# A change to a kernel

A Trainium2 kernel in Tile. Each change is traced through the code before it is run; then its result is given, and at the end why.

## The inputs

From the reference program:

~~~python
D_MODEL = 1024
BATCH = 1
SEQ = 512
DEPTH = 2
GRID_W = 64
CTX_LEN = 256
N_MIXERS = 2
NA_HEADS = 16
NA_HEAD_DIM = D_MODEL // NA_HEADS
NA_KH_MAX = 8
NA_KW = 16
NA_KB = 2 * NA_KW
NA_NCB = GRID_W // NA_KW
SG_CHUNK = 128
SG_HALF = 3 * D_MODEL
SG_GROUP_CH = 128
SG_GROUPS = SG_HALF // SG_GROUP_CH
MLP_HIDDEN = 4 * D_MODEL
N_ATTN_LAYERS = (DEPTH + N_MIXERS - 1) // N_MIXERS
N_SG_LAYERS = DEPTH // N_MIXERS
EPS = 1e-6
NEG_INF = -1e30
kernel_name = "hybrid_natten_gmlp_dit_prefix"
_drawn_inputs = setup_inputs
def setup_inputs(seed: int = 0) -> dict:
    key = jax.random.key(seed)
    ks = jax.random.split(key, 24)
    f32 = jnp.float32
    nrm = lambda k, shape, s: jax.random.normal(k, shape, f32) * s
    D = D_MODEL
    return {
        "x": nrm(ks[0], (BATCH, SEQ, D), 1.0),
        "c": nrm(ks[1], (BATCH, D), 1.0),
        "ctx": nrm(ks[2], (BATCH, CTX_LEN, D), 1.0),
        "c_ctx": nrm(ks[3], (D,), 1.0),
        "ada_w": nrm(ks[4], (DEPTH, D, 6 * D), 0.5 * D ** -0.5),
        "ada_b": nrm(ks[5], (DEPTH, 6 * D), 0.02),
        "norm1_g": 1.0 + nrm(ks[6], (DEPTH, D), 0.02),
        "norm2_g": 1.0 + nrm(ks[7], (DEPTH, D), 0.02),
        "mlp_w1": nrm(ks[8], (DEPTH, D, MLP_HIDDEN), D ** -0.5),
        "mlp_w2": nrm(ks[9], (DEPTH, MLP_HIDDEN, D), MLP_HIDDEN ** -0.5),
        "na_w_qkv": nrm(ks[10], (N_ATTN_LAYERS, D, 3 * D), D ** -0.5),
        "na_q_norm": 1.0 + nrm(ks[11], (N_ATTN_LAYERS, NA_HEAD_DIM), 0.02),
        "na_k_norm": 1.0 + nrm(ks[12], (N_ATTN_LAYERS, NA_HEAD_DIM), 0.02),
        "na_rpb": nrm(ks[13], (N_ATTN_LAYERS, NA_HEADS, 2 * NA_KH_MAX - 1, 2 * NA_KW - 1), 0.02),
        "na_w_o": nrm(ks[14], (N_ATTN_LAYERS, D, D), D ** -0.5),
        "sg_w_in": nrm(ks[15], (N_SG_LAYERS, D, 2 * SG_HALF), D ** -0.5),
        "sg_b_in": nrm(ks[16], (N_SG_LAYERS, 2 * SG_HALF), 0.02),
        "sg_ln_g": 1.0 + nrm(ks[17], (N_SG_LAYERS, SG_HALF), 0.02),
        "sg_ln_b": nrm(ks[18], (N_SG_LAYERS, SG_HALF), 0.02),
        "sg_w_s": nrm(ks[19], (N_SG_LAYERS, SG_GROUPS, SG_CHUNK, SG_CHUNK), SG_CHUNK ** -0.5),
        "sg_b_s": 1.0 + nrm(ks[20], (N_SG_LAYERS, SG_GROUPS, SG_CHUNK), 0.02),
        "sg_w_o": nrm(ks[21], (N_SG_LAYERS, SG_HALF, D), SG_HALF ** -0.5),
    }
def setup_inputs(seed=0):
    import zlib
    import numpy as np
    out = dict(_drawn_inputs(seed))
    spreads = {}
    factors = {'norm1_g': 8.0,
     'norm2_g': 4.423,
     'na_q_norm': 8.0,
     'na_k_norm': 8.0,
     'na_rpb': 26.619,
     'sg_b_in': 8.0,
     'sg_ln_g': 32.915,
     'sg_ln_b': 35.32,
     'sg_b_s': 34.1}
    for name, (base, spread) in spreads.items():
        noise = np.random.default_rng([zlib.crc32(name.encode()), seed]).standard_normal(out[name].shape)
        drawn = base * np.exp(spread * noise) if base else spread * noise
        out[name] = __import__('jax').numpy.asarray(drawn.astype(out[name].dtype))
    for name, factor in factors.items():
        out[name] = (out[name] * factor).astype(out[name].dtype)
    return out
~~~

## The kernel

This version passes the check below.

~~~python
from contextlib import ExitStack
import numpy as np
import concourse.bass as bass
import concourse.tile as tile
from concourse import mybir
from concourse.masks import make_identity
from concourse._compat import with_exitstack
F32 = mybir.dt.float32
F32R = mybir.dt.float32r
AF = mybir.ActivationFunctionType
ALU = mybir.AluOpType
AX = mybir.AxisListType
PSUM = bass.MemoryType.PSUM
P = 128
D = 1024
KC = D // P
T = 512
TC = 256
NPAIR = 8
HID = 4096
SGH = 3072
NG = 24
EPS = 1e-6
UNIT = 1536
KOFF = (0, 1, 3, 4)
COL_N1 = (0, 16)
COL_N2 = (8, 24)
COL_ADAB = 32
COL_BINU = 128
COL_CC = 152
NCOLS = 168
SECTIONS = [("qkv", NPAIR * KC, 384), ("o", KC * NPAIR, P),
            ("1a0", 128, P), ("2a0", 128, P), ("1a1", 128, P), ("2a1", 128, P),
            ("v", 6 * KC, 512),
            ("u0", 48, P), ("s0", 48, P), ("u1", 48, P), ("s1", 48, P),
            ("u2", 48, P), ("s2", 48, P), ("u3", 48, P), ("s3", 48, P),
            ("1b0", 128, P), ("2b0", 128, P), ("1b1", 128, P), ("2b1", 128, P)]
COLUMNS = sum(n * w for _, n, w in SECTIONS)
class Weights:
    def __init__(self, nc, raw_pool, pool, wall, ahead=2):
        self.nc, self.raw_pool, self.pool, self.ahead, self.wall = nc, raw_pool, pool, ahead, wall
        self.first, self.width = {}, {}
        c = 0
        for key, n, w in SECTIONS:
            self.first[key], self.width[key] = c, w
            c += n * w
        self.tiles = {}
        self.raw = {}
        self.loaded = self.done = 0
        self.more, self.parts = None, 4
    def load(self, unit, note=lambda i: None):
        while self.loaded <= min(unit, self.wall.shape[0] - 1):
            raw = self.raw_pool.tile([P, UNIT], F32, tag="raw", bufs=2, name="raw")
            note(self.nc.sync.dma_start(out=raw, in_=self.wall[self.loaded]))
            self.raw[self.loaded] = raw
            self.loaded += 1
    def casts(self, act, vec):
        self.load(self.done)
        raw = self.raw.pop(self.done)
        pool = self.more if self.more is not None and self.done % 4 == 3 else self.pool
        hi = pool.tile([P, UNIT], F32R, tag="whi", name="whi")
        lo = pool.tile([P, UNIT], F32R, tag="wlo", name="wlo")
        self.tiles[self.done] = (hi, lo)
        self.done += 1
        def part(c):
            cs = slice(c, c + UNIT // self.parts)
            act.copy(out=hi[:, cs], in_=raw[:, cs])
            vec.tensor_tensor(out=lo[:, cs], in0=raw[:, cs], in1=hi[:, cs], op=ALU.subtract)
        return [lambda c=c: part(c) for c in range(0, UNIT, UNIT // self.parts)]
    def upto(self, unit):
        while self.done <= min(unit, self.wall.shape[0] - 1):
            for part in self.casts(self.nc.scalar, self.nc.vector):
                part()
    def get(self, key, i):
        w = self.width[key]
        u, c = divmod(self.first[key] + i * w, UNIT)
        assert c + w <= UNIT
        self.upto(u + self.ahead - 1)
        hi, lo = self.tiles[u]
        return hi[:, c:c + w], lo[:, c:c + w]
@with_exitstack
def backbone_kernel(ctx: ExitStack, tc: tile.TileContext, x0T, xT, cols, ada0, ada1, qknorm, bias_t,
                    wall, wsT, bs, binv, lngb, out):
    nc = tc.nc
    vec, act, pe, pool = nc.vector, nc.scalar, nc.tensor, nc.gpsimd
    const = ctx.enter_context(tc.tile_pool(name="const", bufs=1))
    raw_pool = ctx.enter_context(tc.tile_pool(name="rawp", bufs=2))
    hp = ctx.enter_context(tc.tile_pool(name="hp", bufs=1))
    ps = ctx.enter_context(tc.tile_pool(name="ps", bufs=1, space=PSUM))
    def bank(tag, bufs):
        return ps.tile([P, 512], F32, tag=tag, bufs=bufs, name="ps_" + tag)
    def mm():
        return bank("mm", 3)
    W = Weights(nc, raw_pool, ctx.enter_context(tc.tile_pool(name="wa", bufs=3)), wall)
    ident = const.tile([P, P], F32, name="ident")
    make_identity(nc, ident)
    ones = const.tile([P, P], F32, name="ones")
    vec.memset(ones, 1.0)
    eps = const.tile([P, 1], F32, name="eps")
    vec.memset(eps, EPS)
    col = const.tile([P, NCOLS], F32, name="col")
    mod = const.tile([P, 96], F32, name="mod")
    modc = const.tile([P, 16], F32, name="modc")
    A1 = [const.tile([P, KC], F32, name=f"A1_{l}") for l in range(2)]
    A2 = [const.tile([P, KC], F32, name=f"A2_{l}") for l in range(2)]
    A1c = const.tile([P, KC], F32, name="A1c")
    def mcol(l, v, kc):
        i = (l * 6 + v) * KC + kc
        return mod[:, i:i + 1]
    def mvec(l, v):
        i = (l * 6 + v) * KC
        return mod[:, i:i + KC]
    h_hi = [hp.tile([P, T], F32R, tag=f"hh{k}", name=f"hh{k}") for k in range(KC)]
    h_lo = [hp.tile([P, T], F32R, tag=f"hl{k}", name=f"hl{k}") for k in range(KC)]
    class Norm:
        def __init__(self, sp):
            self.sp = sp
            self.acc = sp.tile([P, T], F32, tag="acc", name="acc")
        def add(self, k, xk, c0, c1, eng):
            a = self.acc[:, c0:c1]
            if k == 0:
                act.activation(out=a, in_=xk[:, c0:c1], func=AF.Square)
            else:
                sq = self.sp.tile([P, c1 - c0], F32, tag=f"sq{c1 - c0}", name="sq")
                act.activation(out=sq, in_=xk[:, c0:c1], func=AF.Square)
                eng.tensor_tensor(out=a, in0=a, in1=sq, op=ALU.add)
        def finish(self, c0, c1):
            w = c1 - c0
            sps = bank("s", 2)
            pe.matmul(sps[:, :w], lhsT=ones, rhs=self.acc[:, c0:c1], start=True, stop=True)
            r = self.sp.tile([P, T], F32, tag="rstd", name="rstd")[:, c0:c1]
            act.activation(out=r, in_=sps[:, :w], func=AF.Sqrt, scale=1.0 / D, bias=eps)
            vec.reciprocal(out=r, in_=r)
            return r
    def modulated(sp, x, r, c0, c1, A, shift, hi, lo):
        for k in range(KC):
            t = sp.tile([P, T // 2], F32, tag="nt", bufs=3, name="nt")
            xk, hk, lk = x[k][:, c0:c1], hi[k][:, c0:c1], lo[k][:, c0:c1]
            if k % 3 == 1:
                pool.tensor_tensor(out=t, in0=xk, in1=r, op=ALU.mult)
                act.activation(out=t, in_=t, func=AF.Identity, scale=A[:, k:k + 1], bias=shift(k))
                act.copy(out=hk, in_=t)
                vec.tensor_tensor(out=lk, in0=t, in1=hk, op=ALU.subtract)
            else:
                vec.scalar_tensor_tensor(out=t, in0=xk, scalar=A[:, k:k + 1], in1=r, op0=ALU.mult, op1=ALU.mult)
                act.activation(out=hk, in_=t, func=AF.Identity, bias=shift(k))
                vec.scalar_tensor_tensor(out=lk, in0=t, scalar=shift(k), in1=hk, op0=ALU.add, op1=ALU.subtract)
    in_order = tc.keep_in_program_order
    class InOrder:
        def __init__(self, engine):
            self.engine = engine
        def __getattr__(self, name):
            f = getattr(self.engine, name)
            return lambda *a, **k: in_order(f(*a, **k))
    HALVES = ((0, T // 2), (T // 2, T))
    def products(o, terms, start, stop, shared=False, eng=pe):
        n = len(terms) * 3
        i = 0
        for (ah, al), (bh, bl) in terms:
            for a, b in ((ah, bh), (ah, bl), (al, bh)):
                eng.matmul(o, lhsT=a, rhs=b, start=start and i == 0, stop=stop and i == n - 1,
                           skip_group_check=shared)
                i += 1
    def qkv_products(o, t, w, k, begin=True, shared=False, eng=pe):
        if t < 4:
            s = slice(t * P, (t + 1) * P)
            products(o[:, :384], [((h_hi[k][:, s], h_lo[k][:, s]), w)], begin and k == 0, k == KC - 1,
                     eng=eng)
        else:
            s = slice((t - 4) * P, (t - 3) * P)
            products(o[:, :256], [((hc_hi[k][:, s], hc_lo[k][:, s]), (w[0][:, P:], w[1][:, P:]))],
                     begin and k == 0, k == KC - 1, shared, eng)
    act.dma_start(out=col, in_=cols)
    cb_pool = ExitStack()
    cbp = cb_pool.enter_context(tc.tile_pool(name="cbp", bufs=1, side="right"))
    cb = cbp.tile([P, D], F32, name="cb")
    gain = const.tile([P, 2, 64], F32, name="gain")
    kgain = const.tile([P, 64], F32, name="kgain")
    hc_stack = ExitStack()
    hcp = hc_stack.enter_context(tc.tile_pool(name="hcp", bufs=1))
    hc_hi = [hcp.tile([P, TC], F32R, name=f"hch{k}") for k in range(KC)]
    hc_lo = [hcp.tile([P, TC], F32R, name=f"hcl{k}") for k in range(KC)]
    def gains(o, scale, n0):
        vec.scalar_tensor_tensor(out=o, in0=scale, scalar=1.0, in1=col[:, n0:n0 + KC],
                                 op0=ALU.add, op1=ALU.mult)
    pre_stack = ExitStack()
    pre = pre_stack.enter_context(tc.tile_pool(name="pre", bufs=1))
    cc = pre.tile([P, KC, 32], F32, name="cc")
    vec.memset(cc, 0.0)
    act.activation(out=cc[:, :, :2], in_=col[:, COL_CC:COL_CC + 16].rearrange("p (k i) -> p k i", i=2), func=AF.Silu)
    o0 = [mm(), mm(), mm(), bank("o", 1)]
    oc = bank("t", 2)
    o0 += [oc[:, :256], oc[:, 256:]]
    with pre_stack:
        x0l = pre.tile([P, KC, T], F32, name="x0l")
        x0c = pre.tile([P, KC, TC], F32, name="x0c")
        rl = pre.tile([P, T], F32, name="rl")
        rc = pre.tile([P, TC], F32, name="rc")
        junk = pre.tile([P, 1], F32, name="junk")
        x0 = [x0l[:, :, :TC], x0l[:, :, TC:], x0c]
        pe_, vec_, act_ = InOrder(pe), InOrder(vec), InOrder(act)
        def squares(i):
            sq = pre.tile([P, KC, TC], F32, tag="psq", bufs=2, name="psq")
            for ks in (slice(0, KC // 2), slice(KC // 2, KC)):
                act_.activation(out=sq[:, ks], in_=x0[i][:, ks], func=AF.Square)
            return sq
        def fold(sq):
            h = KC // 2
            vec_.tensor_tensor(out=sq[:, :h], in0=sq[:, :h], in1=sq[:, h:], op=ALU.add)
        def total(sq, n):
            sps = bank("s", 2)
            for k in range(n):
                pe_.matmul(sps[:, :TC], lhsT=ones, rhs=sq[:, k], start=k == 0, stop=k == n - 1)
            return sps[:, :TC]
        def root(total, rr):
            act_.activation(out=rr, in_=total, func=AF.Sqrt, scale=1.0 / D, bias=eps)
            vec_.reciprocal(out=rr, in_=rr)
        def ada_load(g):
            aw = []
            for k in range(0, KC, 4):
                a = pre.tile([P, 4, 2, 256], F32, tag="aw", bufs=6, name="aw")
                for j in range(4):
                    src = ada0[k + j].rearrange("p (s c) -> p s c", s=2)[:, :, g * 256:(g + 1) * 256]
                    in_order(nc.sync.dma_start(out=a[:, j], in_=src))
                aw.append(a)
            return aw
        def ada_rows(g, aw):
            r = bank("s", 2)
            for k in range(KC):
                for n in range(4):
                    ns = slice(32 * n, 32 * n + 32)
                    pe_.matmul(r[ns, :P], lhsT=cc[:, k], rhs=aw[k // 4][:, k % 4, n // 2, (n % 2) * P:(n % 2 + 1) * P],
                              start=k == 0, stop=k == KC - 1, tile_position=(0, 32 * n))
            row = pre.tile([P, P], F32, tag="row", bufs=2, name="row")
            act_.copy(out=row, in_=r[:, :P])
            return row
        def ada_cols(g, row):
            tp = bank("t", 2)
            pe_.transpose(tp[:, :P], row, ident)
            tpv = tp[:, :P].rearrange("p (s c i) -> p s c i", s=2, c=2)
            def two(ap):
                return ap.rearrange("p (s c) -> p s c", s=2)[:, :, 2 * g:2 * g + 2]
            gs = slice(2 * g, 2 * g + 2)
            for m, A, i in ((mod[:, 0:16], A1[0], 0), (modc, A1c, 1)):
                vec_.tensor_tensor(out=two(m), in0=tpv[:, :, :, i], in1=two(col[:, COL_ADAB:COL_ADAB + 16]), op=ALU.add)
                vec_.scalar_tensor_tensor(out=A[:, gs], in0=m[:, KC + 2 * g:KC + 2 * g + 2], scalar=1.0,
                                         in1=col[:, COL_N1[0] + 2 * g:COL_N1[0] + 2 * g + 2],
                                         op0=ALU.add, op1=ALU.mult)
        lat = (x0l, rl, h_hi, h_lo, A1[0], mod)
        con = (x0c, rc, hc_hi, hc_lo, A1c, modc)
        def chunks(g, tokens, first=(), then=()):
            xs, rr, hi, lo, A, B = tokens
            ks = (2 * g, 2 * g + 1)
            ts = [pre.tile([P, T], F32, tag="h32", bufs=3, name="h32")[:, :rr.shape[-1]] for k in ks]
            for step in first:
                step()
            for k, t in zip(ks, ts):
                vec_.scalar_tensor_tensor(out=t, in0=xs[:, k], scalar=A[:, k:k + 1], in1=rr, op0=ALU.mult, op1=ALU.mult)
                act_.activation(out=hi[k], in_=t, func=AF.Identity, bias=B[:, k:k + 1])
            for k, t in zip(ks, ts):
                vec_.scalar_tensor_tensor(out=lo[k], in0=t, scalar=B[:, k:k + 1], in1=hi[k], op0=ALU.add, op1=ALU.subtract)
            for step in then:
                step()
        def lat_products(k, ts=range(4)):
            for t in ts:
                qkv_products(o0[t], t, W.get("qkv", k), k, eng=pe_)
        def con_products(g):
            for k in (2 * g, 2 * g + 1):
                for t in (4, 5):
                    qkv_products(o0[t], t, W.get("qkv", k), k, begin=t != 5, shared=True, eng=pe_)
        W.ahead = 1
        act_.activation(out=junk, in_=eps, func=AF.Sqrt)
        in_order(nc.sync.dma_start(out=x0[0], in_=x0T[0]))
        in_order(nc.sync.dma_start(out=x0[1], in_=x0T[1]))
        aw = [ada_load(0)]
        W.load(0, in_order)
        aw.append(ada_load(1))
        in_order(nc.sync.dma_start(out=x0[2], in_=x0T[2]))
        W.load(1, in_order)
        aw.append(ada_load(2))
        aw.append(ada_load(3))
        for n in range(2):
            o = bank("s", 2)
            for i in range(4):
                pe_.matmul(o[:, i * P:(i + 1) * P], lhsT=cc[:, 4 * n + i, 0:1].broadcast_to([P, P]), rhs=ident,
                           start=True, stop=True)
            act_.copy(out=cb[:, n * 512:(n + 1) * 512], in_=o)
        sa = squares(0)
        ta = total(sa, KC)
        sb = squares(1)
        fold(sb)
        tb = total(sb, KC // 2)
        root(ta, rl[:, :TC])
        root(tb, rl[:, TC:])
        row = ada_rows(0, aw[0])
        cast = W.casts(act_, vec_)
        cast[0]()
        ada_cols(0, row)
        chunks(0, lat, (), cast[1:])
        sc = squares(2)
        fold(sc)
        lat_products(0)
        row = ada_rows(1, aw[1])
        lat_products(1, range(2))
        ada_cols(1, row)
        lat_products(1, range(2, 4))
        chunks(1, lat)
        tc_ = total(sc, KC // 2)
        root(tc_, rc)
        cast = W.casts(act_, vec_)
        for step in cast:
            step()
        lat_products(2)
        chunks(0, con)
        row = ada_rows(2, aw[2])
        lat_products(3, range(2))
        ada_cols(2, row)
        lat_products(3, range(2, 4))
        chunks(1, con)
        con_products(0)
        chunks(2, lat)
        con_products(1)
        lat_products(4)
        row = ada_rows(3, aw[3])
        chunks(2, con)
        lat_products(5, range(2))
        ada_cols(3, row)
        lat_products(5, range(2, 4))
        con_products(2)
        chunks(3, lat)
        lat_products(6)
        for step in W.casts(act_, vec_):
            step()
        lat_products(7)
        chunks(3, con)
        con_products(3)
        for step in W.casts(act_, vec_):
            step()
        W.ahead = 2
        act.dma_start(out=gain[:, 0], in_=qknorm[0].partition_broadcast(P))
        act.dma_start(out=gain[:, 1], in_=qknorm[0].partition_broadcast(P))
        act.dma_start(out=kgain, in_=qknorm[1].partition_broadcast(P))
        vec.tensor_scalar(out=kgain, in0=kgain, scalar1=0.125, scalar2=None, op0=ALU.mult)
        vec.tensor_tensor(out=gain, in0=gain, in1=kgain.unsqueeze(1).broadcast_to([P, 2, 64]), op=ALU.mult)
    ap_stack = ExitStack()
    otp = ap_stack.enter_context(tc.tile_pool(name="otp", bufs=1, side="right", reuse_waits="tile"))
    OT = [otp.tile([P, T], F32, tag=f"ot{p}", name=f"ot{p}") for p in range(NPAIR - 1)]
    at_stack = ExitStack()
    aq = at_stack.enter_context(tc.tile_pool(name="aq", bufs=1, reuse_waits="tile"))
    at = at_stack.enter_context(tc.tile_pool(name="at", bufs=1, reuse_waits="tile"))
    def ada_block(i):
        idx = 16 + i
        a = cbp.tile([P, D], F32, tag="adaraw", name="adaraw")
        nc.sync.dma_start(out=a, in_=ada1[i])
        vec.tensor_tensor_reduce(out=a, in0=a, in1=cb, scale=1.0, scalar=0.0, op0=ALU.mult, op1=ALU.add,
                                 accum_out=mod[:, idx:idx + 1])
        if idx % KC == KC - 1:
            s = idx - KC + 1
            vec.tensor_tensor(out=mod[:, s:s + KC], in0=mod[:, s:s + KC],
                              in1=col[:, COL_ADAB + s:COL_ADAB + s + KC], op=ALU.add)
            l, v = divmod(idx // KC, 6)
            if v == 1:
                gains(A1[l], mvec(l, 1), COL_N1[l])
            if v == 4:
                gains(A2[l], mvec(l, 4), COL_N2[l])
    NPB = 8
    NV = [3, 3, 3, 3, 3, 3]
    vv = [[at.tile([P, 256], F32R, name=f"vv{b}_{t}") for b in range(NV[t])] for t in range(6)]
    pbuf = [at.tile([P, 640], F32, name=f"pb{i}") for i in range(NPB)]
    for b in pbuf:
        pool.memset(b.rearrange("p (s k) -> p s k", s=2)[:, :, :64], 0.0)
    bt = at.tile([P, 5, 256], F32, name="bt")
    pool.memset(bt[:, 4], 0.0)
    pairs = {}
    pe_ = InOrder(pe)
    RAW_BUFS = (2, 1, 2)
    def evict(p, t, o):
        st = pairs.setdefault(p, {"raw": {}})
        if "ss" not in st:
            st["ss"] = aq.tile([P, 20], F32, tag="ss", bufs=2, name="ss")
        n, s0 = (256, t * 4) if t < 4 else (128, 16 + (t - 4) * 2)
        i = t // 2
        if i not in st["raw"]:
            st["raw"][i] = aq.tile([P, 2, n], F32, tag=f"raw{i}", bufs=RAW_BUFS[i], name=f"raw{i}")
        sq = aq.tile([P, 256], F32, tag="sqa", bufs=2, name="sqa")
        act.activation(out=sq[:, :n], in_=o[:, :n], func=AF.Square)
        act.copy(out=st["raw"][i][:, t % 2], in_=o[:, :n])
        ov = o[:, n:n + 128].rearrange("p (h d) -> p h d", h=2)
        vx = vv[t][p % NV[t]].rearrange("p (x d) -> p x d", d=64)
        vhv, vlv = vx[:, 0:4:3], vx[:, 1:3]
        act.copy(out=vhv, in_=ov)
        vec.tensor_tensor(out=vlv, in0=ov, in1=vhv, op=ALU.subtract)
        last = vec.reduce_sum(st["ss"][:, s0:s0 + n // 64], sq[:, :n].rearrange("p (h d) -> p h d", d=64),
                              axis=AX.X)
        if p > 0 and t < 4 and 4 * (p - 1) + t < 24:
            with tc.issue_after(last.ins):
                ada_block(4 * (p - 1) + t)
    def a_steps(p, ts):
        open_ = {}
        def step(t, k):
            if k == 0:
                open_[t] = mm()
            qkv_products(open_[t], t, W.get("qkv", p * KC + k), k, eng=pe_)
            if k == KC - 1:
                evict(p, t, open_[t])
        return [lambda t=t, k=k: step(t, k) for t in ts for k in range(KC)]
    def f_steps(p):
        def norm():
            st = pairs[p]
            ss, raw = st["ss"], st["raw"]
            act.activation(out=ss, in_=ss, func=AF.Sqrt, scale=1.0 / 64, bias=eps)
            vec.reciprocal(out=ss, in_=ss)
            for i, n in ((2, 4), (0, 8), (1, 8)):
                rv = raw[i].rearrange("p t (h d) -> p (t h) d", d=64)
                vec.tensor_tensor(out=rv, in0=rv, in1=ss[:, 8 * i:8 * i + n].unsqueeze(2).broadcast_to([P, n, 64]),
                                  op=ALU.mult)
            for r in (raw[0], raw[1]):
                pool.tensor_tensor(out=r[:, :, :P], in0=r[:, :, :P],
                                   in1=gain.rearrange("p h d -> p (h d)").unsqueeze(1).broadcast_to([P, 2, P]),
                                   op=ALU.mult)
        def split(srcs):
            tb = bank("t", 2)
            n = len(srcs) * P
            for i, s in enumerate(srcs):
                pe_.transpose(tb[:, i * P:(i + 1) * P], s, ident)
            hi = aq.tile([P, T], F32R, tag="th", bufs=2, name="th")[:, :n]
            lo = aq.tile([P, T], F32R, tag="tl", bufs=2, name="tl")[:, :n]
            act.copy(out=hi, in_=tb[:, :n])
            vec.tensor_tensor(out=lo, in0=tb[:, :n], in1=hi, op=ALU.subtract)
            return hi, lo
        def keys(context):
            if context:
                pairs[p]["qk"] = [[aq.tile([P, n], F32R, tag=f"{w}_{h}", name=f"{w}_{h}") for h in range(2)]
                                  for w, n in (("q1", T), ("q2", T), ("kk", 960))]
            raw, kk = pairs[p]["raw"], pairs[p]["qk"][2]
            cs = slice(T, T + TC) if context else slice(0, T)
            hi, lo = split([raw[2][:, t, :] for t in range(2)] if context else
                           [raw[t // 2][:, t % 2, P:] for t in range(4)])
            for h in range(2):
                s = slice(64 * h, 64 * h + 64)
                nc.sync.dma_start(out=kk[h][:64, cs].bitcast(F32), in_=hi[s].bitcast(F32))
                nc.sync.dma_start(out=kk[h][64:, cs].bitcast(F32), in_=lo[s].bitcast(F32))
        def queries():
            raw, (q1, q2, _) = pairs[p]["raw"], pairs[p]["qk"]
            hi, lo = split([raw[t // 2][:, t % 2, :P] for t in range(4)])
            for h in range(2):
                s = slice(64 * h, 64 * h + 64)
                nc.sync.dma_start(out=q1[h][:64].bitcast(F32), in_=hi[s].bitcast(F32))
                nc.sync.dma_start(out=q1[h][64:].bitcast(F32), in_=lo[s].bitcast(F32))
                nc.sync.dma_start(out=q2[h][:64].bitcast(F32), in_=lo[s].bitcast(F32))
                nc.sync.dma_start(out=q2[h][64:].bitcast(F32), in_=hi[s].bitcast(F32))
        return [norm, lambda: keys(True), lambda: keys(False), queries]
    def both(kk, j):
        a = 64 * KOFF[j]
        if a == 0:
            return kk[:, :T + TC].rearrange("p (s k) -> p s k", k=256)[:, 0:3:2]
        return kk[:, a:a + 2 * (T - a)].rearrange("p (s k) -> p s k", s=2)[:, :, :256]
    def s_steps(n):
        p, h = divmod(n, 2)
        sm = []
        def step(j):
            q1, q2, kk = (a[h] for a in pairs[p]["qk"])
            if j == 0:
                nc.sync.dma_start(out=bt[:, :4], in_=bias_t[n])
                sm.append(at.tile([P, 3, 4], F32, tag="sm", bufs=2, name="sm"))
            m = sm[0]
            pb = pbuf[(4 * n + j) % NPB].rearrange("p (s k) -> p s k", s=2)[:, :, 64:]
            s = bank("s", 2)
            js = slice(j * P, (j + 1) * P)
            keys = both(kk, j)
            pe_.matmul(s, lhsT=q1[:, js], rhs=keys, start=True, stop=False)
            pe_.matmul(s, lhsT=q2[:, js], rhs=keys, start=False, stop=True)
            jc = slice(j, j + 1)
            vec.tensor_tensor_reduce(out=pb, in0=s.rearrange("p (s k) -> p s k", s=2), in1=bt[:, j:5:4 - j], scale=-1.0,
                                     scalar=3e38, op0=ALU.add, op1=ALU.min, accum_out=m[:, 0, jc])
            act.activation(out=pb, in_=pb, func=AF.Exp, scale=-1.0, bias=m[:, 0, jc], accum_out=m[:, 1, jc])
            if j == 3:
                vec.reciprocal(out=m[:, 2], in_=m[:, 1])
                for i in range(4):
                    pb = pbuf[(4 * n + i) % NPB]
                    pool.tensor_scalar(out=pb[:, 64:], in0=pb[:, 64:], scalar1=m[:, 2, i:i + 1], scalar2=0.0,
                                       op0=ALU.mult, op1=ALU.add)
        return [lambda j=j: step(j) for j in range(4)]
    KEY_TILES = ((4, [(j, 384) for j in range(4)]), (5, [(j, 512) for j in range(4)]),
                 (0, [(0, 64), (1, 0)]), (1, [(0, 192), (1, 128), (2, 0)]),
                 (2, [(1, 256), (2, 128), (3, 64)]), (3, [(2, 256), (3, 192)]))
    oh, ol = h_hi, h_lo
    def rowmajor(ap):
        return ap.rearrange("p (r g c) -> p g r c", r=8, g=8)
    def v_steps(n):
        p, h = divmod(n, 2)
        vs = slice(128 * h, 128 * h + 128)
        split, o = {}, []
        def turn(i):
            kt, blocks = KEY_TILES[i]
            tb = bank("t", 2)
            cs = slice(blocks[0][0] * P, (blocks[-1][0] + 1) * P)
            for j, c0 in blocks:
                pe_.transpose(tb[:, j * P:(j + 1) * P], pbuf[(4 * n + j) % NPB][:, c0:c0 + P], ident)
            ph = at.tile([P, T], F32R, tag="ph", bufs=2, name="ph")
            pl = at.tile([P, T], F32R, tag="pl", bufs=2, name="pl")
            act.copy(out=ph[:, cs], in_=tb[:, cs])
            vec.tensor_tensor(out=pl[:, cs], in0=tb[:, cs], in1=ph[:, cs], op=ALU.subtract)
            split[i] = ph[:, cs], pl[:, cs], cs
        def multiply(i):
            if i == 0:
                o.append(bank("o", 1))
            kt = KEY_TILES[i][0]
            ph, pl, cs = split[i]
            for a, part in enumerate((ph, pl)):
                pe_.matmul(o[0][:, cs], lhsT=vv[kt][p % NV[kt]][:, vs], rhs=part, start=i == 0 and a == 0,
                           stop=i == 5 and a == 1)
        def grid(ap):
            return ap.rearrange("p (g r c) -> p g r c", g=8, r=8)
        def finish():
            main, other = slice(64 * h, 64 * h + 64), slice(64 - 64 * h, 128 - 64 * h)
            side = at.tile([P, T], F32, tag="side", bufs=1, name="side")[main]
            act.copy(out=side, in_=o[0][other])
            if p < NPAIR - 1:
                vec.tensor_tensor(out=rowmajor(OT[p][main]), in0=grid(o[0][main]), in1=grid(side), op=ALU.add)
            else:
                vec.tensor_tensor(out=side, in0=o[0][main], in1=side, op=ALU.add)
                act.copy(out=rowmajor(oh[p][main]), in_=grid(side))
                vec.tensor_tensor(out=rowmajor(ol[p][main]), in0=grid(side), in1=rowmajor(oh[p][main]), op=ALU.subtract)
        def step(i):
            if i > 1:
                multiply(i - 2)
            if i < 6:
                turn(i)
            if i == 7:
                finish()
        return [lambda i=i: step(i) for i in range(8)]
    def weave(main, fill):
        for i, e in enumerate(main):
            e()
            for f in fill[i * len(fill) // len(main):(i + 1) * len(fill) // len(main)]:
                f()
    def order(names, **steps):
        return [steps[n[0]][int(n[1:])] for n in names.split() if int(n[1:]) < len(steps[n[0]])]
    def o_halves(k):
        act.copy(out=oh[k], in_=OT[k])
        vec.tensor_tensor(out=ol[k], in0=OT[k], in1=oh[k], op=ALU.subtract)
    o_open = {}
    def o_steps(ms, ks):
        def step(m, k):
            if k == 0:
                o_open[m] = mm() if m < 3 else bank("s", 2)
            products(o_open[m], [(W.get("o", m * NPAIR + k), (oh[k], ol[k]))], k == 0, k == NPAIR - 1, eng=pe_)
        return [lambda m=m, k=k: step(m, k) for k in ks for m in ms]
    for t in range(6):
        evict(0, t, o0[t])
    f = f_steps(0)
    f[0]()
    a = a_steps(1, (0, 1, 4))
    weave([lambda: None, f[1], f[2], f[3]], a[:12] + a[12:])
    for p in range(NPAIR):
        s = s_steps(2 * p)
        v = v_steps(2 * p - 1) if p else []
        if p + 1 < NPAIR:
            fill = a_steps(p + 1, (5, 2, 3))
        else:
            fill = o_steps(range(3), range(2, 5))
        weave(order("s0 v0 v1 s1 v2 s2 v3 v4 s3 v5 v6 v7", s=s, v=v), fill)
        s = s_steps(2 * p + 1)
        v = v_steps(2 * p)
        if p + 1 < NPAIR:
            f = f_steps(p + 1)
            if p + 2 < NPAIR:
                fill = a_steps(p + 2, (0, 1, 4))
            else:
                for k in range(6):
                    o_halves(k)
                fill = o_steps(range(3), range(2))
            weave(order("f0 s0 v0 v1 s1 f1 v2 s2 v3 f2 v4 s3 v5 f3 v6 v7", s=s, v=v, f=f), fill)
        else:
            o_halves(6)
            weave(order("s0 s1 v0 v1 s2 s3 v2 v3 v4 v5 v6 v7", s=s, v=v), o_steps(range(3), range(5, 7)))
    W.ahead = 1
    weave(v_steps(2 * NPAIR - 1), o_steps((3,), range(7)))
    for f in o_steps(range(4), (7,)):
        f()
    W.ahead = 2
    at_stack.close()
    hc_stack.close()
    W.more = ctx.enter_context(tc.tile_pool(name="wb", bufs=1, reuse_waits="tile"))
    banks = [3]
    def mm():
        i = banks[0] % 6
        banks[0] += 1
        return bank(*(("mm", 3), ("mm", 3), ("mm", 3), ("t", 2), ("t", 2), ("o", 1))[i])
    xp = ctx.enter_context(tc.tile_pool(name="xp", bufs=1, reuse_waits="tile"))
    xall = xp.tile([P, KC, T], F32, name="xall")
    for i in range(2):
        ks = slice(i * KC // 2, (i + 1) * KC // 2)
        nc.sync.dma_start(out=xall[:, ks], in_=xT[:, ks])
    x = [xall[:, k] for k in range(KC)]
    def normed(nm, A, shift):
        def go(c0, c1):
            r = nm.finish(c0, c1)
            modulated(xp, x, r, c0, c1, A, shift, h_hi, h_lo)
        return go
    def residual(sec, K, hi, lo, gate, opened=(), tail=0, nm=None, then=None, dst=None):
        def wts(m):
            return [W.get(sec, m * K + k) for k in range(K)]
        def update(m, o, c0, c1, eng):
            vec.scalar_tensor_tensor(out=x[m][:, c0:c1], in0=o[:, c0:c1], scalar=gate(m), in1=x[m][:, c0:c1],
                                     op0=ALU.mult, op1=ALU.add)
            if nm is not None:
                nm.add(m, x[m], c0, c1, eng)
            if dst is not None:
                act.dma_start(out=dst[m][:, c0:c1], in_=x[m][:, c0:c1])
        for m in opened:
            update(m, opened[m], 0, T, pool)
        for m in range(len(opened), KC - tail):
            o = mm()
            w = wts(m)
            products(o, [(w[k], (hi[k], lo[k])) for k in range(K)], True, True)
            update(m, o, 0, T, pool)
        if tail:
            ms = range(KC - tail, KC)
            w = {m: wts(m) for m in ms}
            o = {m: mm() for m in ms}
            for c0, c1 in HALVES:
                for m in ms:
                    products(o[m][:, c0:c1], [(w[m][k], (hi[k][:, c0:c1], lo[k][:, c0:c1])) for k in range(K)],
                             True, True)
                    update(m, o[m], c0, c1, vec)
                if then is not None:
                    then(c0, c1)
    nm = Norm(xp)
    residual("o", NPAIR, oh, ol, lambda m: mcol(0, 2, m), o_open, tail=3, nm=nm,
             then=normed(nm, A2[0], lambda k: mcol(0, 3, k)))
    ap_stack.close()
    def mlp(l, s, ada_from, ada_to, nm, then, dst):
        with tc.tile_pool(name=f"mlp{l}", bufs=1, reuse_waits="tile") as sp:
            nxt = ada_from
            for half in range(2):
                hh, hl = [], []
                sec = f"1{s}{half}"
                def hidden(m, o):
                    r = sp.tile([P, T], F32, tag="relu", bufs=2, name="relu")
                    act.activation(out=r, in_=o, func=AF.Relu)
                    vec.scalar_tensor_tensor(out=r, in0=o, scalar=0.0, in1=r, op0=ALU.max, op1=ALU.mult)
                    a = sp.tile([P, T], F32R, tag=f"mh{m}", name=f"mh{m}")
                    b = sp.tile([P, T], F32R, tag=f"ml{m}", name=f"ml{m}")
                    act.copy(out=a, in_=r)
                    last = vec.tensor_tensor(out=b, in0=r, in1=a, op=ALU.subtract)
                    hh.append(a), hl.append(b)
                    return last
                lead = 4 if half == 0 else 0
                w = [[W.get(sec, m * KC + k) for k in range(KC)] for m in range(lead)]
                o = [mm() for m in range(lead)]
                if lead:
                    for c0, c1 in HALVES:
                        for k in range(KC):
                            for m in range(lead):
                                products(o[m][:, c0:c1], [(w[m][k], (h_hi[k][:, c0:c1], h_lo[k][:, c0:c1]))],
                                         k == 0, k == KC - 1)
                for m in range(16):
                    if m < lead:
                        om = o[m]
                    else:
                        wm = [W.get(sec, m * KC + k) for k in range(KC)]
                        om = mm()
                        products(om, [(wm[k], (h_hi[k], h_lo[k])) for k in range(KC)], True, True)
                    last = hidden(m, om)
                    for _ in range(2):
                        if nxt < ada_to:
                            with tc.issue_after(last.ins):
                                ada_block(nxt)
                            nxt += 1
                fin = half == 1
                residual(f"2{s}{half}", 16, hh, hl, lambda m: mcol(l, 5, m), tail=2 if fin else 0,
                         nm=nm if fin else None, then=then if fin else None, dst=dst if fin else None)
    nm = Norm(xp)
    mlp(0, "a", 24, 80, nm, normed(nm, A1[1], lambda k: mcol(1, 0, k)), None)
    cb_pool.close()
    with tc.tile_pool(name="sg", bufs=1, reuse_waits="tile") as sp:
        v = sp.tile([P, 4, SGH], F32, name="v")
        stats = [sp.tile([P, 6, 6], F32, name=f"st{n}") for n in range(4)]
        mv = sp.tile([P, 4, 2], F32, name="mv")
        rs = sp.tile([P, 4], F32, name="rs")
        for b in range(6):
            w = [W.get("v", b * KC + k) for k in range(KC)]
            bb = sp.tile([P, 512], F32, tag="bc", bufs=2, name="bc")
            act.dma_start(out=bb, in_=binv[b].partition_broadcast(P))
            for n in range(4):
                ns = slice(n * P, (n + 1) * P)
                o = mm()
                products(o, [((h_hi[k][:, ns], h_lo[k][:, ns]), w[k]) for k in range(KC)], True, True)
                vs = v[:, n, b * 512:(b + 1) * 512]
                vec.tensor_tensor(out=vs, in0=o, in1=bb, op=ALU.add)
                act.activation(out=vs, in_=vs, func=AF.Gelu)
                vec.bn_stats(out=stats[n][:, b], in_=vs)
        for n in range(4):
            vec.bn_aggr(out=mv[:, n], in_=stats[n])
        act.activation(out=rs, in_=mv[:, :, 1], func=AF.Sqrt, bias=eps)
        vec.reciprocal(out=rs, in_=rs)
        nmr = sp.tile([P, 4], F32, name="nmr")
        vec.scalar_tensor_tensor(out=nmr, in0=mv[:, :, 0], scalar=-1.0, in1=rs, op0=ALU.mult, op1=ALU.mult)
        def layer_norm(b):
            gl = sp.tile([P, 512], F32, tag="bc", bufs=2, name="bc")
            act.dma_start(out=gl, in_=lngb[b].partition_broadcast(P))
            gb, lb = gl[:, :256], gl[:, 256:]
            vs = v[:, :, b * 256:(b + 1) * 256]
            for n in range(4):
                act.activation(out=vs[:, n], in_=vs[:, n], func=AF.Identity, scale=rs[:, n:n + 1],
                               bias=nmr[:, n:n + 1])
            vec.tensor_tensor(out=vs, in0=vs, in1=gb.unsqueeze(1).broadcast_to([P, 4, 256]), op=ALU.mult)
            (vec if b == 0 else pool).tensor_tensor(out=vs, in0=vs, in1=lb.unsqueeze(1).broadcast_to([P, 4, 256]), op=ALU.add)
        layer_norm(0)
        nm = Norm(xp)
        for part in range(4):
            gh, gl = [], []
            for i in range(6):
                g = part * 6 + i
                if g % 2 == 0 and g < NG - 2:
                    layer_norm(g // 2 + 1)
                bsb = sp.tile([P, P], F32, tag="bsb", bufs=2, name="bsb")
                act.dma_start(out=bsb, in_=bs[g].partition_broadcast(P))
                ws = sp.tile([P, P], F32, tag="ws", bufs=2, name="ws")
                act.dma_start(out=ws, in_=wsT[g])
                o = mm()
                w = [W.get(f"u{part}", i * KC + k) for k in range(KC)]
                products(o, [(w[k], (h_hi[k], h_lo[k])) for k in range(KC)], True, True)
                u = sp.tile([P, T], F32, tag="u", bufs=3, name="u")
                act.activation(out=u, in_=o, func=AF.Gelu, bias=col[:, COL_BINU + g:COL_BINU + g + 1])
                s = bank("s", 2)
                for n in range(4):
                    pe.matmul(s[:, n * P:(n + 1) * P], lhsT=v[:, n, g * P:(g + 1) * P], rhs=ws,
                              start=True, stop=True)
                gt = sp.tile([P, T], F32, tag="gt", bufs=1, name="gt")
                vec.tensor_tensor(out=gt.rearrange("p (n t) -> p n t", n=4),
                                  in0=s.rearrange("p (n t) -> p n t", n=4),
                                  in1=bsb.unsqueeze(1).broadcast_to([P, 4, P]), op=ALU.add)
                vec.tensor_tensor(out=u, in0=u, in1=gt, op=ALU.mult)
                a = sp.tile([P, T], F32R, tag=f"gh{i}", name=f"gh{i}")
                b = sp.tile([P, T], F32R, tag=f"gl{i}", name=f"gl{i}")
                act.copy(out=a, in_=u)
                vec.tensor_tensor(out=b, in0=u, in1=a, op=ALU.subtract)
                gh.append(a), gl.append(b)
            fin = part == 3
            residual(f"s{part}", 6, gh, gl, lambda m: mcol(1, 2, m), tail=5 if fin else 0,
                     nm=nm if fin else None,
                     then=normed(nm, A2[1], lambda k: mcol(1, 3, k)) if fin else None)
    mlp(1, "b", 80, 80, None, None, out)
def _token_order():
    t = np.arange(T).reshape(8, 8, 8)
    return t.transpose(1, 0, 2).reshape(-1)
def _stationary(w):
    k, m = w.shape
    return w.reshape(k // P, P, m // P, P).transpose(2, 0, 1, 3).reshape(-1, P, P)
def _wall(f):
    p = {"qkv": f["na_w_qkv"][0].reshape(KC, P, 3, NPAIR, P).transpose(3, 0, 1, 2, 4).reshape(-1, P, 384),
         "o": _stationary(f["na_w_o"][0])}
    for l, s in ((0, "a"), (1, "b")):
        for h in range(2):
            cut = slice(h * HID // 2, (h + 1) * HID // 2)
            p[f"1{s}{h}"] = _stationary(f["mlp_w1"][l][:, cut])
            p[f"2{s}{h}"] = _stationary(f["mlp_w2"][l][cut])
    win = f["sg_w_in"][0]
    p["v"] = win[:, SGH:].reshape(KC, P, 6, 512).transpose(2, 0, 1, 3).reshape(-1, P, 512)
    for t in range(4):
        cut = slice(t * SGH // 4, (t + 1) * SGH // 4)
        p[f"u{t}"] = _stationary(win[:, cut])
        p[f"s{t}"] = _stationary(f["sg_w_o"][0][cut])
    flat = np.concatenate([p[k].transpose(1, 0, 2).reshape(P, -1) for k, _, _ in SECTIONS], 1)
    pad = -COLUMNS % UNIT
    flat = np.concatenate([flat, np.zeros((P, pad), flat.dtype)], 1)
    return flat.reshape(P, -1, UNIT).transpose(1, 0, 2)
def _bias(rpb):
    j = np.arange(4)[:, None, None]
    qt = np.arange(P)[None, :, None]
    kt = np.arange(256)[None, None, :]
    qcol = 16 * j + 8 * (qt // 64) + qt % 8
    qrow = (qt // 8) % 8
    kcol = 8 * (np.array(KOFF)[:, None, None] + kt // 64) + kt % 8
    krow = (kt // 8) % 8
    w0 = np.clip(qcol - 8, 0, 48)
    valid = (kcol >= w0) & (kcol < w0 + 16)
    rr = np.broadcast_to(krow - qrow + 7, valid.shape)
    cr = np.clip(kcol - qcol + 15, 0, 30)
    b = rpb[:, rr, cr]
    b = np.where(valid[None], b, np.float32(-1e30)).astype(rpb.dtype, copy=False)
    return b.transpose(0, 2, 1, 3)
def _arrange(i):
    f = {k: np.asarray(v) for k, v in i.items()}
    order = _token_order()
    a = {}
    xk = f["x"][0].T.reshape(KC, P, T)
    a["xT"] = xk.transpose(1, 0, 2)
    x0 = xk[:, :, order]
    a["ctxT"] = f["ctx"][0].T.reshape(KC, P, TC)
    a["x0T"] = np.stack([v.transpose(1, 0, 2) for v in (x0[:, :, :TC], x0[:, :, TC:], a.pop("ctxT"))], 0)
    def colv(v):
        return v.reshape(-1, P).T
    a["cols"] = np.concatenate(
        [colv(f["norm1_g"][0]), colv(f["norm2_g"][0]), colv(f["norm1_g"][1]), colv(f["norm2_g"][1]),
         colv(f["ada_b"].reshape(-1)), colv(f["sg_b_in"][0, :SGH]),
         np.stack([colv(f["c"][0]), colv(f["c_ctx"])], -1).reshape(P, 16)], 1)
    a["ada0"] = f["ada_w"][0, :, :2 * D].reshape(KC, P, 2 * D)
    rest = np.concatenate([f["ada_w"][0, :, 2 * D:], f["ada_w"][1]], 1)
    a["ada1"] = rest.T.reshape(-1, P, D)
    a["qknorm"] = np.concatenate([f["na_q_norm"], f["na_k_norm"]], 0)
    a["bias_t"] = _bias(f["na_rpb"][0])
    a["wall"] = _wall(f)
    a["wsT"] = f["sg_w_s"][0].transpose(0, 2, 1)
    a["bs"] = f["sg_b_s"][0]
    a["binv"] = f["sg_b_in"][0, SGH:].reshape(6, 512)
    a["lngb"] = np.concatenate([f["sg_ln_g"][0].reshape(12, 256), f["sg_ln_b"][0].reshape(12, 256)], 1)
    return {k: np.ascontiguousarray(v) for k, v in a.items()}
_ORDER = ["x0T", "xT", "cols", "ada0", "ada1", "qknorm", "bias_t", "wall", "wsT", "bs", "binv", "lngb"]
def kernel(**inputs):
    import concourse.bacc as _bacc
    from concourse.bass_utils import run_bass_kernel_spmd as _run
    arrays = _arrange(inputs)
    nc = _bacc.Bacc("TRN2", target_bir_lowering=False, num_devices=1)
    args = [nc.dram_tensor(k, arrays[k].shape, mybir.dt.from_np(arrays[k].dtype), kind="ExternalInput").ap()
            for k in _ORDER]
    args.append(nc.dram_tensor("out", (KC, P, T), F32, kind="ExternalOutput").ap())
    with tile.TileContext(nc) as tc:
        backbone_kernel(tc, *args)
    r = _run(nc, [arrays], core_ids=[0])
    got = np.asarray(r.results[0]["out"]).reshape(D, T)
    return np.ascontiguousarray(got.T)[None]
~~~

## The check

Each version is built for the chip and then run in the instruction-level simulator with its race detector on. The run must end, and the outputs must be finite and agree with the reference within bounds. A version can fail by a data race, a semaphore race, a deadlock, NaN or inf, wrong values, a read of memory that it has not written, or a refusal by the build. The simulator fills memory that was never written with NaN and refuses most reads of bytes that still belong to an earlier tile. Tile gives a tile its slot at its first write; tiles of one tag take their slots in the order in which the code first writes them, while other ready work may be reordered; a deadlock over slots is found when the kernel is built. The race detector takes semaphore waits and drains, with what follows from them, as order. Queue order serves between TensorE's matmuls and transposes, except in the row-tile case below; on another engine it does not order a compute instruction's write after an earlier compute instruction's read, whatever the distance. It also counts as data races, when nothing orders them, two engines on one PSUM bank and 32-partition quadrant, reads included; two matmuls from different row tiles of one tiling mode into one bank and quadrant; and two Pool instructions in which different Q7 cores both read or both write the same 16 partitions, the cores being counted from each operand's start partition. A wait on an engine's compute instruction covers its earlier compute instructions. Most reads of SBUF or PSUM bytes last written under another tensor's name are refused, padding included.

## Change 1, to the kernel above

~~~diff
--- before.py
+++ after.py
@@ -371,8 +371,9 @@
         pool.memset(b.rearrange("p (s k) -> p s k", s=2)[:, :, :64], 0.0)
     bt = at.tile([P, 5, 256], F32, name="bt")
     pool.memset(bt[:, 4], 0.0)
+    ADA = (0, 6, 3, 3, 3, 3, 3, 3, 0, 0, 0, 0)
     pairs = {}
-    pe_ = InOrder(pe)
+    pe_ = pe
     RAW_BUFS = (2, 1, 2)
     def evict(p, t, o):
         st = pairs.setdefault(p, {"raw": {}})
@@ -392,9 +393,9 @@
         vec.tensor_tensor(out=vlv, in0=ov, in1=vhv, op=ALU.subtract)
         last = vec.reduce_sum(st["ss"][:, s0:s0 + n // 64], sq[:, :n].rearrange("p (h d) -> p h d", d=64),
                               axis=AX.X)
-        if p > 0 and t < 4 and 4 * (p - 1) + t < 24:
+        if t < ADA[p]:
             with tc.issue_after(last.ins):
-                ada_block(4 * (p - 1) + t)
+                ada_block(sum(ADA[:p]) + t)
     def a_steps(p, ts):
         open_ = {}
         def step(t, k):
@@ -473,10 +474,13 @@
             jc = slice(j, j + 1)
             vec.tensor_tensor_reduce(out=pb, in0=s.rearrange("p (s k) -> p s k", s=2), in1=bt[:, j:5:4 - j], scale=-1.0,
                                      scalar=3e38, op0=ALU.add, op1=ALU.min, accum_out=m[:, 0, jc])
-            act.activation(out=pb, in_=pb, func=AF.Exp, scale=-1.0, bias=m[:, 0, jc], accum_out=m[:, 1, jc])
-            if j == 3:
-                vec.reciprocal(out=m[:, 2], in_=m[:, 1])
-                for i in range(4):
+            last = act.activation(out=pb, in_=pb, func=AF.Exp, scale=-1.0, bias=m[:, 0, jc], accum_out=m[:, 1, jc])
+            if p >= NPAIR - 2 and j < ADA[n - 4]:
+                with tc.issue_after(last.ins):
+                    ada_block(sum(ADA[:n - 4]) + j)
+            if j % 2:
+                vec.reciprocal(out=m[:, 2, j - 1:j + 1], in_=m[:, 1, j - 1:j + 1])
+                for i in (j - 1, j):
                     pb = pbuf[(4 * n + i) % NPB]
                     pool.tensor_scalar(out=pb[:, 64:], in0=pb[:, 64:], scalar1=m[:, 2, i:i + 1], scalar2=0.0,
                                        op0=ALU.mult, op1=ALU.add)
@@ -535,8 +539,6 @@
             e()
             for f in fill[i * len(fill) // len(main):(i + 1) * len(fill) // len(main)]:
                 f()
-    def order(names, **steps):
-        return [steps[n[0]][int(n[1:])] for n in names.split() if int(n[1:]) < len(steps[n[0]])]
     def o_halves(k):
         act.copy(out=oh[k], in_=OT[k])
         vec.tensor_tensor(out=ol[k], in0=OT[k], in1=oh[k], op=ALU.subtract)
@@ -560,7 +562,7 @@
             fill = a_steps(p + 1, (5, 2, 3))
         else:
             fill = o_steps(range(3), range(2, 5))
-        weave(order("s0 v0 v1 s1 v2 s2 v3 v4 s3 v5 v6 v7", s=s, v=v), fill)
+        weave(v[:2] + s[:2] + v[2:3] + s[2:] + v[3:], fill)
         s = s_steps(2 * p + 1)
         v = v_steps(2 * p)
         if p + 1 < NPAIR:
@@ -571,10 +573,10 @@
                 for k in range(6):
                     o_halves(k)
                 fill = o_steps(range(3), range(2))
-            weave(order("f0 s0 v0 v1 s1 f1 v2 s2 v3 f2 v4 s3 v5 f3 v6 v7", s=s, v=v, f=f), fill)
+            weave(f[:1] + s[:2] + v[:1] + s[2:] + v[1:2] + f[1:2] + v[2:3] + f[2:3] + v[3:4] + f[3:] + v[4:], fill)
         else:
             o_halves(6)
-            weave(order("s0 s1 v0 v1 s2 s3 v2 v3 v4 v5 v6 v7", s=s, v=v), o_steps(range(3), range(5, 7)))
+            weave(s[:2] + v[:1] + s[2:] + v[1:], o_steps(range(3), range(5, 7)))
     W.ahead = 1
     weave(v_steps(2 * NPAIR - 1), o_steps((3,), range(7)))
     for f in o_steps(range(4), (7,)):
~~~

### Trace

1. The hunks in order.
 - (a) `ADA` is a new tuple of twelve integers.
 - (b) `pe_ = InOrder(pe)` becomes `pe_ = pe`, so attention matmuls and transposes (PSUM tags mm, s, t, o) lose the forced program order.
 - (c) `evict` calls `ada_block` under `t < ADA[p]` with index `sum(ADA[:p]) + t` (tag adaraw, columns of `mod`).
 - (d) In `s_steps`, an optional `ada_block` follows the Exp, and the reciprocal and Pool scaling run in pairs at j = 1 and 3 (tile sm, `pbuf`).
 - (e) `order` is removed.
 - (f) The three weaves are re-sequenced with slices of `s`, `v` and `f`.

2. `ADA` indices. Does every block 0 to 23 still run exactly once, and before its use?
 - p=0 has count 0. p=1 has 6, so i = t = 0..5.
 - p=2 starts at 6 and gives 6, 7, 8. p=3 gives 9..11, p=4 gives 12..14, p=5 gives 15..17, p=6 gives 18..20, p=7 gives 21..23. The total is 24.
 - `mlp(0, "a", 24, 80, ...)` continues at 24, so there is no hole and no repeat.

3. Does the closing branch `idx % KC == KC - 1` see all its columns? It fires at i = 7, 15 and 23.
 - Tiles are evicted in the order t = 0, 1, 4 and then 5, 2, 3. For p=1 the blocks come as 0, 1, 4, 5, 2, 3, all before p=2's t=1, which is i=7.
 - i=15 is p=5's t=0, after 12..14 of p=4. For p=4 and p=7 the order t = 0, 1, 2 is ascending.
 - i=23 is p=7's t=2, traced in the first weave of p=6, after 21 and 22. It runs `gains(A2[0], ...)`, which is read first in the "o" residual, after the loop. The columns are written before they are read.

4. The new call in `s_steps` is guarded by `p >= NPAIR - 2 and j < ADA[n - 4]`. p ≥ 6 means n = 12..15 and indices 8..11, all zero, so the body never runs. Smaller n short-circuits, so no negative or overlong index is evaluated.

5. The paired normalisation. At j=1, `vec.reciprocal(out=m[:, 2, 0:2], in_=m[:, 1, 0:2])` reads accumulators that the Exp steps j=0 and j=1 wrote. At j=3 it handles 2:4. Is anything unwritten read? No: each column of `m[:, 1]` has its own `accum_out` earlier in the same tile.
 - `pool.tensor_scalar` runs on `pbuf[(4n+i)%8]` for i = j-1, j, each buffer once, SBUF only, all operands starting at partition 0. Core k therefore stays on its own 16 partitions.
 - It runs in place over columns 64..639, which include the zero pad 320..383. Multiplying zero by a finite reciprocal and adding 0 leaves zero. The middle pad was memset before, so it is written.

6. The removed `order`. It had three uses, and all three are replaced by slices. The `order` in `_arrange` is a local array. No name dangles.

7. First weave: `v[:2] + s[:2] + v[2:3] + s[2:] + v[3:]`. All 8 v steps and 4 s steps appear once, and for p=0 `v` is empty.
 - `s_steps(2p)` writes buffers 0..3, while `v_steps(2p-1)` reads 4..7.
 - The previous reader of 0..3 is `v_steps(2p-2)`, complete in the preceding weave.

8. Second weave: f0, s0, s1, v0, s2, s3, v1, f1, v2, f2, v3, f3, v4..v7. Each step appears once.
 - `s_steps(2p+1)` writes 4..7, last read by `v_steps(2p-1)` one weave earlier. `v_steps(2p)` reads 0..3, scaled in the first weave.
 - f1 creates new `q1`, `q2`, `kk` with one slot per tag. Could an s step still need the old ones? All four s steps now precede f1, so every accessor of the old tiles comes earlier in the code, a looser cycle than before.
 - f0 reads `ss` and `raw` of pair p+1, whose six evictions end in the first weave.

9. The last pair: `s[:2] + v[:1] + s[2:] + v[1:]`. `o_halves(6)` reads `OT[6]`, finished by `v_steps(13)` in the first weave of p=7. `oh` aliases `h_hi`, whose last qkv reader for pair 7 was traced in the first weave of p=6, while `o_halves(0..5)` come in the second. This holds.

10. V buffers: `vv[t][p % 3]`. In the second weave of p, eviction of p+2 writes slot (p+2)%3 = (p-1)%3. Its last reader `v_steps(2p-1)` was in the first weave. In that first weave, p+1 is written while p-1 is read, which are different slots.

11. Plain `pe`: can an accumulation be broken by reordering? In `multiply`, i=0, a=0 carries start and covers all 512 columns, because KEY_TILES[0] has j = 0..3. Every later matmul overlaps it, so the write dependency keeps it first. Later pairs on disjoint columns, such as [0,256) and [256,512), do not touch each other's sums.
 - The s tile has two matmuls over the whole bank, and each mm tile holds one group over one region. No second group shares these banks, so the clearing of a whole 2 KiB bank by the first matmul, which the Trainium skill's PSUM page describes, hits no foreign partial sum.
 - Transposes into `tb` take separate columns and accumulate nothing.

12. Does dropping the order open a data race? Cross-engine reads of the banks are still covered by dependencies on the tiles. The mlp and sg matmuls already use `pe` directly with the same `products`. Full-height operands mean no differing row tiles.

13. Slots. Can a tile's first write wait on an accessor that itself waits on it?
 - t: each `tb` is consumed in its own step. ph/pl have two slots, and step i runs `multiply(i-2)` before `turn(i)`. o: `finish` precedes the next head's `multiply(0)`.
 - mm: three `o_open` tiles are held only after the last `a_steps`. s: `o_open[3]` holds one only after all s steps.
 - wa, three slots: pair p+1 uses two units and the lookahead takes one. The next unit's predecessor is released by already-traced a steps.
 - raw1, one slot: the previous pair's `queries` precede the new evict of t=2.
 Each release hangs on earlier code, and each tag is filled in code order, so no cycle forms.

14. Weighing. No fault was met on any schedule. The riskiest change is attention's unordered TensorE stream, closed by the full-bank start matmul in `multiply` and by step 13's releases. What remains is a scheduling surprise over slots. The forecast is that the version passes.

Verdict before the run: it passes the check (chance of passing: 83 in 100).

### Result

The version passed the check. It also gave the right result on a Trainium2 chip.

## Why change 1 passed

A near version read memory that it had not written, or went out of bounds:

~~~text
RuntimeError: Attempt to read data for sbuf tensor ss_799 (id: 148) accessed memory that's potentially conflicting with
  - cc_132 (line 188, id: 52)
~~~

From that version to this one (the hunks that bear on the fault; 4 others are left out):

~~~diff
--- before.py
+++ after.py
@@ -552,30 +554,28 @@
     f = f_steps(0)
     f[0]()
-    a = a_steps(1, (0, 1, 4, 5))
-    weave([lambda: None, f[1], f[2], f[3]], a)
+    a = a_steps(1, (0, 1, 4))
+    weave([lambda: None, f[1], f[2], f[3]], a[:12] + a[12:])
     for p in range(NPAIR):
         s = s_steps(2 * p)
         v = v_steps(2 * p - 1) if p else []
-        f = f_steps(p + 1) if p + 1 < NPAIR else []
-        if p + 2 < NPAIR:
-            fill = a_steps(p + 1, (2, 3)) + a_steps(p + 2, (0,))
-        elif p + 1 < NPAIR:
-            fill = a_steps(p + 1, (2, 3))
+        if p + 1 < NPAIR:
+            fill = a_steps(p + 1, (5, 2, 3))
         else:
             fill = o_steps(range(3), range(2, 5))
-        weave(order("s0 v0 v1 s1 v2 v3 s2 f0 v4 s3 v5 f1 v6 v7", s=s, v=v, f=f), fill)
+        weave(v[:2] + s[:2] + v[2:3] + s[2:] + v[3:], fill)
         s = s_steps(2 * p + 1)
         v = v_steps(2 * p)
         if p + 1 < NPAIR:
+            f = f_steps(p + 1)
             if p + 2 < NPAIR:
-                fill = a_steps(p + 2, (1, 4, 5))
+                fill = a_steps(p + 2, (0, 1, 4))
             else:
                 for k in range(6):
                     o_halves(k)
                 fill = o_steps(range(3), range(2))
-            weave(order("s0 f2 v0 v1 s1 f3 v2 v3 s2 v4 s3 v5 v6 v7", s=s, v=v, f=f), fill)
+            weave(f[:1] + s[:2] + v[:1] + s[2:] + v[1:2] + f[1:2] + v[2:3] + f[2:3] + v[3:4] + f[3:] + v[4:], fill)
         else:
             o_halves(6)
-            weave(order("s0 s1 v0 v1 s2 s3 v2 v3 v4 v5 v6 v7", s=s, v=v), o_steps(range(3), range(5, 7)))
+            weave(s[:2] + v[:1] + s[2:] + v[1:], o_steps(range(3), range(5, 7)))
     W.ahead = 1
     weave(v_steps(2 * NPAIR - 1), o_steps((3,), range(7)))
~~~

The easiest place to break is `norm` in `f_steps`. It applies Sqrt to the whole `ss` tile, all 20 columns, so all six `evict` calls of that pair must come first in the code. Tile orders a read only after writes already traced.

The new version keeps that order. At p=0 the prologue weaves `a_steps(1, (0, 1, 4))`, and `fill = a_steps(p + 1, (5, 2, 3))` drains completely in the first weave, since `weave` spreads the fill to its end. The second weave then begins with `f[:1]`.

The near version put `f0` inside the first weave, after `s2`, beside `a_steps(p + 1, (2, 3)) + a_steps(p + 2, (0,))`. At p=0 `v` is empty, so the main list is s0 s1 s2 f0 s3 f1: six entries for 24 fill steps, four each. Twelve fill steps precede `f0`. Tile t=2 is evicted after eight, but t=3 only after sixteen, so `ss` columns 12 to 15 of pair 1 are unwritten.

The message fits: a read of `ss_799` met bytes of `cc_132`, a tile of the closed `pre` pool. The Sqrt of `norm` at p=0 is the likely reader. The deciding rule is the check's: most reads of SBUF or PSUM bytes last written under another tensor's name are refused. The near version on a chip: not run.

The trace in hindsight. The forecast was right. Step 8 decided it: "f0 reads `ss` and `raw` of pair p+1, whose six evictions end in the first weave". That is the line the near version breaks. Step 14 nevertheless ranked the unordered TensorE stream as the riskiest change; the hunks printed for the near version do not show that line, and its message concerns `ss`.

Steps 11 to 13 rested partly on Tile's unprinted dependency and slot handling. The passing check settles those doubts for the race detector and the build. The right result on the chip shows that the accumulations survived the loss of `InOrder(pe)` there.

To carry over. When interleaved step lists are re-sequenced, count how many fill steps have run before each step that reads a whole tile, and check that the last partial writer of that tile, here `evict` for t=3, is among them.
